# A change to a kernel

A Trainium2 kernel in raw Bass. Each change is traced through the code before it is run; then its result is given, and at the end why.

## The inputs

From the reference program:

~~~python
D_MODEL = 1024
BATCH = 1
SEQ = 256
DEPTH = 1
CHUNK = 64
D_MIX = 2 * D_MODEL
SSD_WIDTH = D_MIX // 2
SSD_HEAD_DIM = 64
SSD_HEADS = SSD_WIDTH // SSD_HEAD_DIM
SSD_GROUPS = 2
SSD_HPG = SSD_HEADS // SSD_GROUPS
SSD_STATE = 128
SSD_CONV = 4
SSD_CONV_CH = SSD_WIDTH + 2 * SSD_GROUPS * SSD_STATE
SC_WIDTH = D_MIX - SSD_WIDTH
SC_GROUP_DIM = 64
SC_GROUPS = SC_WIDTH // SC_GROUP_DIM
SC_CONV = 3
IN_COLS = SSD_WIDTH + SSD_CONV_CH + SSD_HEADS + 3 * SC_WIDTH
N_EXPERT_GROUPS = 4
EXPERTS_PER_GROUP = 8
N_EXPERTS = N_EXPERT_GROUPS * EXPERTS_PER_GROUP
TOP_K_IN_GROUP = 2
D_FF_EXPERT = D_MODEL // 2
EXPERT_BLOCK = 128
EPS = 1e-6
DEPTH_2 = 4
N_MIXERS = 3
N_FOX_LAYERS = (DEPTH_2 + 2) // 3
N_GLA_LAYERS = (DEPTH_2 + 1) // 3
N_GDN_LAYERS = DEPTH_2 // 3
RMS_EPS = 1e-6
FOX_HEADS = 8
FOX_HEAD_DIM = D_MODEL // FOX_HEADS
FOX_WIDTH = FOX_HEADS * FOX_HEAD_DIM
FOX_BLOCK = 128
FOX_FGATE_BIAS = 3.0
FOX_IN_DIM = 4 * FOX_WIDTH + FOX_HEADS
GLA_HEADS = 4
GLA_RANK = 16
def setup_inputs(seed=0):
    out = dict(first_inputs(seed))
    for name, value in second_inputs(seed + 1).items():
        if name != "x":
            out[name + "_2"] = value
    return out
def setup_inputs(seed=0):
    import zlib
    import numpy as np
    out = dict(_drawn_inputs(seed))
    spreads = {}
    factors = {'fox_q_gain_2': 8.0, 'fox_k_gain_2': 8.0, 'gla_o_gain_2': 4.555, 'gdn_o_gain_2': 5.685}
    for name, (base, spread) in spreads.items():
        noise = np.random.default_rng([zlib.crc32(name.encode()), seed]).standard_normal(out[name].shape)
        drawn = base * np.exp(spread * noise) if base else spread * noise
        out[name] = jnp.asarray(drawn.astype(out[name].dtype))
    for name, factor in factors.items():
        out[name] = (out[name] * factor).astype(out[name].dtype)
    return out
~~~

## The kernel

This version passes the check below. Parts that the changes do not touch are left out, as marked.

~~~python
from contextlib import ExitStack
import concourse.bass as bass
from concourse import mybir
F32 = mybir.dt.float32
F32R = mybir.dt.float32r
I32 = mybir.dt.int32
ALU = mybir.AluOpType
ACT = mybir.ActivationFunctionType
AX = mybir.AxisListType
P = 128
T = 256
NT = T // P
D = 1024
KD = D // P
# ... lines 15 to 17 left out
SLOTS = 4
# ... lines 19 to 21 left out
PARTS = 3
SSD_H, SSD_N = 16, 128
SSD_W, SSD_XBC = 1024, 1536
# ... lines 25 to 27 left out
NG, EPG = 4, 8
# ... lines 29 to 35 left out
VEC_A = [("ssd_conv_w", 48), ("ssd_conv_b", 12), ("ssd_norm", 8), ("sc_conv_w", 24), ("sc_norm", 8),
         ("norm_mix", 8), ("norm_ffn", 8), ("fox_q_gain", 2), ("fox_k_gain", 2), ("gla_o_gain", 2),
         ("gla_b_gate", 4), ("gdn_o_gain", 1)]
VEC_B = [("norm_w", 32), ("gdn_conv_w", 64)]
NA = sum(n for _, n in VEC_A)
NB = sum(n for _, n in VEC_B)
VCOL = {}
for _tab, _start in ((VEC_A, 0), (VEC_B, P)):
    for _name, _n in _tab:
        VCOL[_name] = _start
        _start += _n
LAYERS = ["ssd", "fox0", "gla", "gdn", "fox1"]
KINDS = {"ssd": ["channels"] * 11,
# ... lines 49 to 57 left out
OUT_GROUPS = {_l: 2 if _l == "ssd" else 1 for _l in LAYERS}
# ... lines 59 to 66 left out
for _l in LAYERS:
# ... lines 68 to 71 left out
    if _l == "ssd":
# ... lines 73 to 76 left out
for _name, _tiles in (("sc", 8), ("ssd", 8), ("fox0", 16), ("gla", 8), ("gdn_qk", 8), ("gdn_o", 8), ("fox1", 16)):
    ROWN[_name] = (len(ROWN), _n, _tiles)
    _n += _tiles
SOFT_USE = {"ssd": 1, "fox0": 2, "gdn": 3, "fox1": 4}
ROW_USE = {"ssd": 1, "fox0": 2, "gdn": 3, "fox1": 4}
SHARE = {"ssd": 4, "gla": 2}
# ... lines 83 to 91 left out
NORMS = ["ssd", "moe", "fox0", "gla", "gdn", "fox1"]
SPLIT_NORMS = [_n for _n in NORMS if _n != "moe"]
SQS = ["ssd", "moe", "final", "fox0", "gla", "gdn", "fox1"]
# ... lines 95 to 99 left out
def build(nc, x_in, norm_mix, w_in, ssd_conv_w, ssd_conv_b, dt_bias, a_log, d_skip, ssd_norm, sc_conv_w,
          sc_norm, w_out, norm_ffn, w_router_group, w_router_expert, w_gate, w_up, w_down, final_norm,
          norm_w, fox_w_in, fox_b_f, fox_q_gain, fox_k_gain, fox_w_out, gla_w_in, gla_w_gate_up, gla_b_gate,
          gla_o_gain, gla_w_out, gdn_w_in, gdn_conv_w, gdn_a_log, gdn_dt_bias, gdn_o_gain, gdn_w_out, out):
    ctx = ExitStack()
    with ctx:
# ... lines 106 to 109 left out
        ring = sb("ring", [P, SLOTS, SLOT])
# ... lines 111 to 114 left out
        w_h, w_l = sb("w_h", [P, PARTS, UNIT], F32R), sb("w_l", [P, PARTS, UNIT], F32R)
# ... lines 116 to 132 left out
        w_dt = sb("w_dt", [P, KD, SSD_H])
# ... lines 134 to 138 left out
        cols = sb("cols", [16, 8])
        ncols = sb("ncols", [16, 2])
        dsk = sb("dsk", [P, 8])
        heads = sb("heads", [P, 3, 2 * 16])
        rows = sb("rows", [16, 4, T])
# ... lines 144 to 154 left out
        s = {n: sem(n) for n in (
            "x_loaded", "vec_loaded", "small_loaded", "late_loaded", "fnorm_loaded", "out_stored", "ring_used",
            "pool_chain", "ident_ready", "consts_ready",
            "dve_chain", "act_chain", "moe_chain", "pass_chain", "sp_turn",
            "vec_turned", "vec_ready", "cols_ready",
# ... lines 160 to 177 left out
        ready = [sem(f"slot_ready{i}") for i in range(SLOTS)]
# ... lines 179 to 182 left out
        def row_of(r, R, n=P):
            return ident[0:R, r:r + 1].to_broadcast([R, n])
# ... lines 185 to 203 left out
        assert used_floats[0] <= 40 * T
        N_EARLY, N_LATE = 8, 6 + NG
# ... lines 206 to 223 left out
        def slot_value(n):
            return 32 * (n // SLOTS + 1)
# ... lines 226 to 229 left out
                    return s["low_ready"], UNIT_BASE[l] + UNITS * (n - b + 1)
            return s["ring_used"], n - RING_BASE["moe"] + 1
        def unit_of(u):
            for l in LAYERS:
                i, m = (u - UNIT_BASE[l]) // UNITS, (u - UNIT_BASE[l]) % UNITS
                if 0 <= i < PROJ_BLOCKS[l] + 2 * OUT_GROUPS[l]:
                    n = RING_BASE[l] + i
                    w = ring[:, n % SLOTS, :].rearrange("p (c n) -> p c n", n=BLK)
                    if i < PROJ_BLOCKS[l] and KINDS[l][i] == "channels":
                        return n, w[:, :, m * P:(m + 1) * P], P
                    return n, w[:, 2 * m:2 * m + 2, :], BLK
        def part(x, u, width):
            return x[:, u % PARTS, :].rearrange("p (c n) -> p c n", n=width)
        def bank_units(layer, b):
            if KINDS[layer][b // 2] == "channels":
                return UNIT_BASE[layer] + 2 * b + 2
            return UNIT_BASE[layer] + UNITS * (b // 2 + 1)
        def block_halves(w, col):
            v = w[:, col:col + BLK].rearrange("(c p) n -> p c n", p=P)
            return [v[:, 0:4, :], v[:, 4:8, :]]
        up_v = [w.rearrange("(q j) (c p) f -> q c p j f", j=QUAD, p=P) for w in (w_gate, w_up)]
        down_v = w_down.rearrange("(q j) (c p) n -> q c p j n", j=QUAD, p=P)
        def slot_half(i, h):
            return ring[:, i, h * (SLOT // 2):(h + 1) * (SLOT // 2)]
        def moe_halves(i, q, j):
            if j < STEPS_UP:
                return [(slot_half(i, h).rearrange("p (e f) -> p e f", e=QUAD), up_v[h][q, j]) for h in (0, 1)]
            return [(slot_half(i, h).rearrange("p (e f) -> p e f", e=QUAD // 2),
                     down_v[q, j - STEPS_UP][:, 2 * h:2 * h + 2, :]) for h in (0, 1)]
        col_of = {
            "ssd": [SSD_W + BLK * i for i in range(3)] +
                   [SSD_W + SSD_XBC + SSD_H + D + BLK * i for i in range(4)] +
                   [SSD_W + SSD_XBC + SSD_H + BLK * i for i in range(2)] +
                   [BLK * i for i in range(2)],
            "fox0": [BLK * i for i in range(8)], "fox1": [BLK * i for i in range(8)],
            "gla": [BLK * i for i in range(6)],
            "gdn": [BLK * i for i in range(6)],
        }
        w_of = {"ssd": w_in[0], "fox0": fox_w_in[0], "gla": gla_w_in[0], "gdn": gdn_w_in[0], "fox1": fox_w_in[1]}
        wo_of = {"ssd": w_out[0], "fox0": fox_w_out[0], "gla": gla_w_out[0], "gdn": gdn_w_out[0], "fox1": fox_w_out[1]}
        block = ctx.enter_context(nc.Block())
        @block.sync
# ... lines 272 to 291 stand in the diff
            for t in range(NT):
                sp.dma_start(x_res[:, t, :], x_in[0, t * P:(t + 1) * P, :]).then_inc(s["x_loaded"], 16)
            def put(n, halves):
                i = n % SLOTS
                if n >= SLOTS:
                    sp.wait_ge(*released(n - SLOTS))
                for dst, src in halves:
                    sp.dma_start(dst, src).then_inc(ready[i], 16)
# ... lines 300 to 311 stand in the diff
                for i in range(2 * groups):
                    g = groups - 1 - i // 2
                    put_block(RING_BASE[l + "_out"] + i, wo_of[l][g * D:(g + 1) * D, :], BLK * (i % 2))
                if l == "ssd":
                    base = RING_BASE["moe"]
                    for j in range(MOE_STEPS):
                        put(base + j, moe_halves((base + j) % SLOTS, 0, j))
                    with sp.Fori(1, NQ) as q:
                        for j in range(MOE_STEPS):
                            i = (base + j) % SLOTS
                            sp.wait_ge(s["ring_used"], q * MOE_STEPS + (j - SLOTS + 1))
                            sp.sem_inc(s["sp_turn"], 1)
                            for dst, src in moe_halves(i, q, j):
                                sp.dma_start(dst, src).then_inc(ready[i], 16)
                    sp.wait_ge(s["rt_passes"], 1)
                    passes = sp.value_load(count_i[0:1, 0:1], min_val=1, max_val=T // CAP)
                    with sp.If(passes > 1):
                        sp.wait_ge(s["ring_used"], NQ * MOE_STEPS)
                        with sp.Fori(1, passes) as p:
                            with sp.Fori(0, NQ) as q:
                                for j in range(MOE_STEPS):
                                    for dst, src in moe_halves(0, q, j):
                                        sp.dma_start(dst, src).then_inc(ov_ready, 16)
                                    sp.wait_ge(ov_used, (p - 1) * (NQ * MOE_STEPS) + q * MOE_STEPS + (j + 1))
                                    sp.sem_inc(s["sp_turn"], 1)
            for k in range(4):
                n, t = k // 2, k % 2
                sp.wait_ge(s["x_ready"], X_BEFORE["end"] - 3 + k)
                c = slice(n * BLK, (n + 1) * BLK)
                sp.dma_start(out[0, t * P:(t + 1) * P, c], x_res[:, t, c]).then_inc(s["out_stored"], 16)
            sp.wait_ge(s["out_stored"], 16 * 4)
        @block.gpsimd
        def _(pool):
            n = [0]
            def link(ins):
                n[0] += 1
                ins.then_inc(s["pool_chain"], 1)
                pool.wait_ge(s["pool_chain"], n[0])
            link(nc.gpsimd.memset(ident[:], 0.0))
            link(nc.gpsimd.affine_select(out=ident[:], in_=ident[:], compare_op=ALU.not_equal, fill=1.0, base=0,
                                         pattern=[[-1, P]], channel_multiplier=1))
            pool.sem_inc(s["ident_ready"], 1)
# ... lines 354 to 372 left out
            pool.sem_inc(s["consts_ready"], 1)
# ... lines 374 to 379 left out
        def _(act):
# ... lines 381 to 387 left out
            srcs = {"ssd_conv_w": ssd_conv_w, "ssd_conv_b": ssd_conv_b, "ssd_norm": ssd_norm, "sc_conv_w": sc_conv_w,
                    "sc_norm": sc_norm, "norm_mix": norm_mix, "norm_ffn": norm_ffn, "fox_q_gain": fox_q_gain,
                    "fox_k_gain": fox_k_gain, "gla_o_gain": gla_o_gain, "gla_b_gate": gla_b_gate,
                    "gdn_o_gain": gdn_o_gain, "norm_w": norm_w, "gdn_conv_w": gdn_conv_w}
            for tab, dst in zip((VEC_A, VEC_B), staged):
                at = 0
                for name, k in tab:
                    src = srcs[name]
                    flat = src.rearrange("a b c -> (a b c)") if len(src.shape) == 3 else src.rearrange("a b -> (a b)")
                    act.dma_start(dst[at:at + k, :], flat.rearrange("(r p) -> r p", p=P)).then_inc(s["vec_loaded"], 16)
# ... lines 398 to 408 left out
            def high(end):
                for u in range(n_high[0], end):
                    n, w, width = unit_of(u)
                    act.wait_ge(ready[n % SLOTS], slot_value(n))
                    if u >= PARTS:
                        act.wait_ge(s["unit_done"], u - PARTS + 1)
                    af(part(w_h, u, width), w, ACT.Copy).then_inc(s["high_ready"], 1)
                n_high[0] = max(n_high[0], end)
            def layer_start(name):
                if name == "ssd":
# ... lines 419 to 424 left out
                else:
                    half_sum(name, 0)
                    if name != "moe":
                        high(UNIT_BASE[name] + 2)
                    half_sum(name, 1)
                if name not in ("ssd", "moe"):
                    high(UNIT_BASE[name] + 3)
            def out_high(name, pair, src, n=1):
                k = 2 * (pair % 4)
                if pair >= 4:
                    act.wait_ge(s["unit_done"], UNIT_BASE[name + "_out"] + UNITS + pair % 4 + 1)
                af(hnT_h[:, k:k + 2 * n, :], src, ACT.Copy).then_inc(s["out_high"], n)
            def norm_copies(u, col, split=True):
                for b in (0, 2):
                    act.wait_ge(s["turned"], 4 * u + b + 1)
                    for j in (0, 1):
                        i = af(hnT[:, 2 * b + j, :], b2(4 if b and not split else 6)[:, j, :], ACT.Copy,
                               scale=vec[:, col + 2 * b + j:col + 2 * b + j + 1])
                    i.then_inc(s["hnT_act"], 1)
                    if split:
                        act.wait_ge(s["hnT_act"], 2 * u + b // 2 + 1)
                        af(hnT_h[:, 2 * b:2 * b + 2, :], hnT[:, 2 * b:2 * b + 2, :], ACT.Copy).then_inc(s["hnT_high"], 1)
            def copy_bank(layer, b, dst, scale=1.0):
                g = PROJ_BASE[layer] + b
                done = bank_units(layer, b)
                high(min(done + PARTS, UNIT_BASE[layer + "_out"] + PARTS))
                act.wait_ge(s["unit_done"], done)
                af(dst, bank[g % 4][:], ACT.Copy, scale=scale).then_inc(s["proj_copied"], 1)
            def own_copies(layer, banks):
                act.wait_ge(s["proj_copied"], PROJ_BASE[layer] + banks)
            def squares(name, k, src):
                _, before, _ = ROWN[name]
                g = before // 4 + k
                if g >= 2:
                    act.wait_ge(s["sq_summed"], g - 1)
                af(sq[:, g % 2].rearrange("p a b -> p (a b)"), src, ACT.Square).then_inc(s["sq_ready"], 1)
            def silu_z(li, z0, summed):
                act.wait_ge(s["sq_summed"], summed)
                for b in (0, 1):
                    af(sq[:, b].rearrange("p a b -> p (a b)"), cmf[:, (z0 + 4 * b) * T:(z0 + 4 * b + 4) * T],
                       ACT.Tanh).then_inc(s["z_tanh"], 1)
            def softplus_row(k, src, dst, parts):
                act.wait_ge(s["row_arg"], k)
# ... lines 468 to 482 stand in the diff
                copy_bank("ssd", 6 + b, cmf[:, dst[b] * T:(dst[b] + 2) * T], 0.5 if b >= 12 else 1.0)
                if b in (0, 3, 6):
                    k = b // 3
                    act.wait_ge(s["lin_ready"], k + 1)
                    af(vtm[:, 1, :], vtm[:, 0, :], ACT.Tanh).then_inc(s["tanh_ready"], 1)
            for k in range(2):
                act.wait_ge(s["ssd_conv_done"], 3 + k + 1)
                squares("sc", k, cmf[:, (36 + 4 * k) * T:(40 + 4 * k) * T])
            own_copies("ssd", 22)
            silu_z(0, 0, 2)
            act.wait_ge(s["spread_used"], 4)
            out_high("ssd", 0, tiles(36, 8), 4)
            act.wait_ge(s["ssd_dte_arg"], 1)
            af(tok[:, 4, :], tok[:, 4, :], ACT.Exp).then_inc(s["ssd_dte"], 1)
            for i in range(8):
                c, hq = i // 4, i % 4
                act.wait_ge(s["ssd_seg"], i + 1)
                m = hnTf[:, (i % 2) * 512:(i % 2) * 512 + 512]
                if c == 1:
                    ce = hnTf[:, 1024 + (i % 2) * 512:1536 + (i % 2) * 512]
                    if i >= 6:
                        act.wait_ge(s["ssd_y"], i - 1)
                    af(ce, bank[i % 2][:], ACT.Exp)
                af(m, m, ACT.Exp).then_inc(s["ssd_exp"], 1)
            for k in range(2):
                act.wait_ge(s["ssd_yready"], k + 1)
                act.wait_ge(s["z_ready"], 2)
                if k == 0:
                    high(UNIT_BASE["ssd_out"] + UNITS)
                squares("ssd", k, cmf[:, (8 + 4 * k) * T:(12 + 4 * k) * T])
            high(UNIT_BASE["ssd_out"] + 2 * UNITS + PARTS)
            for b in range(4):
                act.wait_ge(s["spread_used"], 4 + b + 1)
                out_high("ssd", 4 + b, tiles(8 + 2 * b, 2))
            high(UNIT_BASE["ssd_out"] + 4 * UNITS)
            layer_start("moe")
            act.dma_start(cmf[:, 40 * T:44 * T], final_norm.rearrange("(a d) -> a d", a=1).to_broadcast([P, D]))\
               .then_inc(s["fnorm_loaded"], 16)
            norm_copies(1, VCOL["norm_ffn"], False)
            act.wait_ge(s["rt_arg"], 1)
            for t in range(NT):
                af(r_eg[:, t, :], r_lg[:, t, 0:NG], ACT.Exp, bias=r_n[:, t, 0:1], accum_out=r_gs[:, t, :])
# ... lines 525 to 548 left out
            def fox(occ, li, name):
                u = NORMS.index(name)
                layer_start(name)
                norm_copies(u, VCOL["norm_w"] + 8 * (0 if occ == 0 else 3))
                softplus_row(SOFT_USE[name], rows[:, 1, :], rows[:, 2, :], 8)
# ... lines 554 to 582 left out
                high(UNIT_BASE[name + "_out"] + 2 * UNITS)
            def gla():
                layer_start("gla")
                norm_copies(NORMS.index("gla"), VCOL["norm_w"] + 8)
# ... lines 587 to 592 left out
                for b in range(4):
                    copy_bank("gla", 4 + b, vtm[:, b % 2, (b // 2) * BLK:(b // 2 + 1) * BLK])
                    if b:
                        act.wait_ge(s["gla_dec"], 1)
                        dst, src, scale = ((20, 16, 1.0), (24, 16, -1.0), (28, 28, 1.0))[b - 1]
                        af(tf(dst, 4), tf(src, 4), ACT.Exp, scale=scale / 16).then_inc(s["gla_exp"], 1)
# ... lines 599 to 613 left out
                high(UNIT_BASE["gla_out"] + 2 * UNITS)
            def gdn():
                layer_start("gdn")
                norm_copies(NORMS.index("gdn"), VCOL["norm_w"] + 16)
                softplus_row(SOFT_USE["gdn"], rows[:, 1, :], rows[:, 2, :], 8)
                act.wait_ge(s["gdn_row_free"], 1)
                af(rows[0:8, 0], bank[5][0:8, T:2 * T], ACT.Exp, scale=-1.0).then_inc(s["gdn_beta_exp"], 1)
# ... lines 621 to 659 left out
                high(UNIT_BASE["gdn_out"] + 2 * UNITS)
# ... lines 661 to 665 left out
        def _(dve):
# ... lines 667 to 701 left out
            def out_low(name, pair, src, n=1):
                k = 2 * (pair % 4)
                dve.wait_ge(s["out_high"], PAIR_BASE[name] + pair + n)
                v.tensor_tensor(hnT_l[:, k:k + 2 * n, :], src, hnT_h[:, k:k + 2 * n, :].bitcast(F32),
                                ALU.subtract).then_inc(s["out_low"], n)
            def moe_norm(col):
                u = NORMS.index("moe")
                for b, src in ((1, 7), (3, 0)):
                    dve.wait_ge(s["turned"], 4 * u + b + 1)
                    for j in (0, 1):
                        i = v.tensor_scalar(hnT[:, 2 * b + j, :], b2(src)[:, j, :],
# ... lines 713 to 718 left out
            def norm(name, col):
                u = NORMS.index(name)
                token_scale(name)
                for t in range(NT):
                    src = vtm if name == "fox0" else x_res
                    v.tensor_scalar(hn[:, t, :], src[:, t, :], ss[:, 4 + t:5 + t], None,
# ... lines 725 to 780 left out
            def conv(src, dst, weights, stride, taps, bias=None):
                n = len(src)
                for d in range(taps):
                    tap = taps - 1 - d
                    for i in range(n):
                        w = vec[:, weights + stride * tap + i:weights + stride * tap + i + 1]
                        if d == 0 and bias is None:
                            x = v.tensor_scalar(dst[i], src[i], w, None, ALU.mult)
                        elif d == 0:
                            x = v.tensor_scalar(dst[i], src[i], w, vec[:, bias + i:bias + i + 1], ALU.mult, ALU.add)
                        else:
                            x = v.scalar_tensor_tensor(out=dst[i][:, d:T], in0=src[i][:, 0:T - d], scalar=w,
# ... lines 793 to 808 left out
            v.tensor_scalar(vec[:, P + 32:P + 96], vec[:, P + 32:P + 96], 0.5, None, ALU.mult).then_inc(s["vec_ready"], 1)
            dve.wait_ge(s["vec_ready"], 1)
            norm("ssd", VCOL["norm_mix"])
# ... lines 812 to 814 left out
            def softplus_args(k, R, src, bias, sign):
                link(v.tensor_scalar(rows[0:R, 0], src, bias, sign, ALU.add, ALU.mult))
                v.scalar_tensor_tensor(out=rows[0:R, 1], in0=rows[0:R, 0], scalar=-1.0, in1=rows[0:R, 0],
                                       op0=ALU.mult, op1=ALU.max).then_inc(s["row_arg"], 1)
                dve.wait_ge(s["row_ln"], k)
            def softplus_tail(R, dst):
                link(v.scalar_tensor_tensor(out=dst, in0=rows[0:R, 0], scalar=0.0, in1=rows[0:R, 2],
                                            op0=ALU.max, op1=ALU.add))
            dve.wait_ge(s["small_done"], 1)
            dve.wait_ge(s["consts_ready"], 1)
            softplus_args(1, 16, bank[5][0:16, 0:T], cols[0:16, 1:2], 1.0)
            softplus_tail(16, rows[0:16, 3])
            link(v.tensor_scalar(rows[0:16, 1], rows[0:16, 3], ncols[0:16, 0:1], None, ALU.mult))
            for c in range(NT):
                x = v.tensor_tensor_scan(rows[0:16, 2, c * P:(c + 1) * P], ones[0:16, :], rows[0:16, 1, c * P:(c + 1) * P],
# ... lines 830 to 834 left out
            for k in range(3):
                dve.wait_ge(s["proj_copied"], 2 * k + 2)
                conv_silu(k, 8 + 4 * k, VCOL["ssd_conv_w"] + 4 * k, 12, VCOL["ssd_conv_b"] + 4 * k,
                          (s["ssd_conv_done"], k + 1))
            for k in range(2):
# ... lines 840 to 842 left out
                link(conv([cm[:, 28 + 4 * k + i, :] for i in range(4)], [cm[:, 36 + 4 * k + i, :] for i in range(4)],
                          VCOL["sc_conv_w"] + 4 * k, 8, 3))
# ... lines 845 to 847 left out
            def sc_out(i, spread):
                return v.scalar_tensor_tensor(out=cm[:, 36 + i, :], in0=spread, scalar=vec[:, VCOL["sc_norm"] + i:VCOL["sc_norm"] + i + 1],
                                              in1=cm[:, 36 + i, :], op0=ALU.mult, op1=ALU.mult)
            xdt = vtm
            for k in range(4):
# ... lines 853 to 855 left out
                dtc = tok[:, 2 + c, 8 * hf:8 * hf + 8].unsqueeze(2).to_broadcast([P, 8, 64])
# ... lines 857 to 869 left out
            v.tensor_tensor(hn[:, 0, :].rearrange("p (h d) -> p h d", d=64), xdt[:, 0, :].rearrange("p (h d) -> p h d", d=64),
                            tok[:, 4, :].unsqueeze(2).to_broadcast([P, 16, 64]), ALU.mult).then_inc(s["ssd_xdte"], 1)
            silu_z(0, 0)
            out_low("ssd", 0, tiles(36, 8), 4)
# ... lines 874 to 877 left out
            for i in range(8):
# ... lines 879 to 891 left out
                gm = tf(28, 2)[:, (2 * c + g) * P:(2 * c + g + 1) * P].unsqueeze(1).to_broadcast([P, 4, P])
                if c == 1:
                    ce = hnTf[:, 1024 + (i % 2) * 512:1536 + (i % 2) * 512].rearrange("p (a b) -> p a b", b=P)
                    v.tensor_tensor(ce, ce, cm[:, 18 + g, P:T].unsqueeze(1).to_broadcast([P, 4, P]), ALU.mult)
                v.tensor_tensor(m4, m4, gm, ALU.mult).then_inc(s["ssd_m"], 1)
            for k in range(2):
                dve.wait_ge(s["ssd_y"], 4 + 2 * k + 2)
                for i in range(4 * k, 4 * k + 4):
                    x = v.scalar_tensor_tensor(out=cm[:, 8 + i, :], in0=cm[:, 8 + i, :], scalar=dsk[:, i:i + 1],
# ... lines 901 to 904 left out
            def ssd_out(i, spread):
                return v.scalar_tensor_tensor(out=cm[:, 8 + i, :], in0=spread, scalar=vec[:, VCOL["ssd_norm"] + i:VCOL["ssd_norm"] + i + 1],
                                              in1=cm[:, 8 + i, :], op0=ALU.mult, op1=ALU.mult)
            rownorm("ssd", 2, 1.0 / BLK, ssd_out, ("ssd", 4, 8))
            add_projection(0)
            moe_norm(VCOL["norm_ffn"])
# ... lines 911 to 915 left out
            def rank(x, n, limit, dst):
                c1, c2 = (c[:, 0:NT * n * n].rearrange("p (t i j) -> p t i j", t=NT, i=n) for c in (r_c1, r_c2))
                other = x.unsqueeze(2).to_broadcast([P, NT, n, n])
                own = x.unsqueeze(3).to_broadcast([P, NT, n, n])
                v.tensor_tensor(c1, other, own, ALU.is_gt)
                link(v.tensor_tensor(c2, other, own, ALU.is_equal))
                link(v.tensor_tensor(c2, c2, earlier[:, 0:n, 0:n].unsqueeze(1).to_broadcast([P, NT, n, n]), ALU.mult))
# ... lines 923 to 928 left out
            in_group = r_gsel.unsqueeze(3).to_broadcast(grid)
# ... lines 930 to 934 left out
            v.tensor_tensor(r_mask.rearrange("p t (g e) -> p t g e", g=NG), r_sel.unsqueeze(2).to_broadcast(grid),
# ... lines 936 to 943 left out
            link(v.tensor_tensor(r_ex, r_ex, r_sum[:, :, 2:3].to_broadcast([P, NT, EPG]), ALU.mult))
            link(v.tensor_tensor(r_gate[:, :, 0:NE].rearrange("p t (g e) -> p t g e", g=NG),
                                 r_ex.unsqueeze(2).to_broadcast(grid), in_group, ALU.mult))
# ... lines 947 to 956 left out
            iota4 = iota[:].unsqueeze(1).to_broadcast([P, QUAD, CAP])
            def select_tokens(q):
                for t in range(NT):
                    place = r_pm[:, t, bass.ds(q * QUAD, QUAD)].unsqueeze(2).to_broadcast([P, QUAD, CAP])
                    x = v.tensor_tensor(m_S[:, t, :].rearrange("p (e c) -> p e c", e=QUAD), iota4, place, ALU.is_equal)
                x.then_inc(s["moe_sel"], 1)
            def gathered(g):
                dve.wait_ge(s["moe_gath"], g + 1)
                for half in (0, 1):
                    gain = vec[:, VCOL["norm_ffn"] + 4 * half:VCOL["norm_ffn"] + 4 * half + 4]
                    x = v.tensor_tensor(m_xg[:, 4 * half:4 * half + 4, :], b4(5 + half)[:],
                                        gain.unsqueeze(2).to_broadcast([P, 4, P]), ALU.mult)
                x.then_inc(s["moe_xg"], 1)
            def dve_quad(q, it, g):
                dve.wait_ge(s["moe_sel"], g + 1)
                for t in range(NT):
                    gate = r_gate[:, t, bass.ds(q * QUAD, QUAD)].unsqueeze(2).to_broadcast([P, QUAD, CAP])
# ... lines 974 to 1023 left out
            def fox(occ, li, name):
                norm(name, VCOL["norm_w"] + 8 * (0 if occ == 0 else 3))
                dve.wait_ge(s["small_done"], li + 1)
                softplus_args(SOFT_USE[name], FOX_H, bank[5][0:FOX_H, 0:T], cols[0:FOX_H, 2 + occ:3 + occ], -1.0)
                softplus_tail(FOX_H, rows[0:FOX_H, 1])
                link(v.tensor_tensor_scan(rows[0:FOX_H, 3], ones[0:FOX_H, 0:1].to_broadcast([FOX_H, T]), rows[0:FOX_H, 1], 0.0, ALU.mult, ALU.subtract))
                v.tensor_scalar(rows[0:FOX_H, 2], rows[0:FOX_H, 3], -1.0, None, ALU.mult).then_inc(s["row_ready"], 1)
                dve.wait_ge(s["row_turned"], ROW_USE[name])
                link(v.tensor_copy(tok[:, 5:7, 0:FOX_H], bank[5][:, T:T + 16].rearrange("p (a b) -> p a b", a=2)))
                def qk_out(i, spread):
                    gain = VCOL["fox_q_gain"] + occ if i < 8 else VCOL["fox_k_gain"] + occ
# ... lines 1035 to 1039 left out
                qcol = VCOL["fox_q_gain"] + occ
# ... lines 1041 to 1044 left out
                def logits(h):
                    dve.wait_ge(s["fox_s"], occ * FOX_H + h + 1)
                    src = bank[f_banks[h % 3]]
                    v.scalar_tensor_tensor(out=f_l[h % 2][:, 0:P], in0=src[:, 0:P], scalar=tok[:, 5, h:h + 1],
                                           in1=negmask[:, 1, :], op0=ALU.add, op1=ALU.add)
                    link(v.scalar_tensor_tensor(out=f_l[h % 2][:, P:3 * P], in0=src[:, P:3 * P],
# ... lines 1051 to 1075 left out
            def ones_free(R, n):
                return ones[0:R, 0:1].to_broadcast([R, n])
            def gla():
                norm("gla", VCOL["norm_w"] + 8)
                dve.wait_ge(s["small_done"], 3)
                v.tensor_copy(rows[0:16, 0], bank[5][0:16, 0:T]).then_inc(s["gla_low"], 1)
                dve.wait_ge(s["gla_gate"], 1)
                for h in range(GLA_H):
                    x = v.tensor_scalar(cm[:, 16 + h, :], b2(4 + h // 2)[:, h % 2, :],
                                        vec[:, VCOL["gla_b_gate"] + h:VCOL["gla_b_gate"] + h + 1], -1.0, ALU.add, ALU.mult)
# ... lines 1086 to 1096 left out
                v.tensor_tensor(tiles(28, 4, 64), cum[:, :, 63:64].to_broadcast([P, 16, 64]), cum,
# ... lines 1098 to 1107 left out
                for k in (0, 1):
                    x = v.tensor_tensor(tiles(24 + 2 * k, 2, P), b4(k), upper64[:].unsqueeze(1).to_broadcast([P, 4, P]),
# ... lines 1110 to 1130 left out
                def out(i, spread):
                    gain = VCOL["gla_o_gain"] + i % 2
# ... lines 1133 to 1136 left out
            def gdn():
                norm("gdn", VCOL["norm_w"] + 16)
                dve.wait_ge(s["small_done"], 4)
                softplus_args(SOFT_USE["gdn"], 8, bank[5][0:8, 0:T], cols[0:8, 5:6], 1.0)
                softplus_tail(8, rows[0:8, 3])
                v.tensor_scalar(rows[0:8, 1], rows[0:8, 3], ncols[0:8, 1:2], None, ALU.mult).then_inc(s["gdn_row_free"], 1)
                dve.wait_ge(s["gdn_row_free"], 1)
                for c in range(NT):
                    x = v.tensor_tensor_scan(rows[0:8, 2, c * P:(c + 1) * P], ones[0:8, :], rows[0:8, 1, c * P:(c + 1) * P],
                                             0.0, ALU.mult, ALU.add)
                dve.wait_ge(s["gdn_beta_exp"], 1)
                link(v.tensor_scalar(rows[0:8, 0], rows[0:8, 0], 1.0, None, ALU.add))
                v.reciprocal(rows[0:8, 0], rows[0:8, 0]).then_inc(s["row_ready"], 1)
                def gdn_conv(k):
                    dve.wait_ge(s["proj_copied"], PROJ_BASE["gdn"] + 2 * k + 2)
                    conv_silu(3 + k, 4 * k, VCOL["gdn_conv_w"] + 4 * k, 16, None, (s["gdn_conv_done"], k + 1))
# ... lines 1153 to 1169 left out
                for k in range(4):
                    c, hf = k // 2, k % 2
                    dve.wait_ge(s["gdn_xt"], k + 1)
                    v.tensor_tensor(vtm[:, c, hf * BLK:(hf + 1) * BLK].rearrange("p (h d) -> p h d", h=4), b4(k % 2),
                                    tok[:, 2 + c, 4 * hf:4 * hf + 4].unsqueeze(2).to_broadcast([P, 4, P]),
# ... lines 1175 to 1179 left out
                for dst, b, col in ((g_kdec, 2, 4), (g_kbg, 3, 5)):
                    x = v.tensor_tensor(dst.rearrange("p (h r d) -> p h r d", h=4, r=2), b4(b).unsqueeze(2).to_broadcast([P, 4, 2, P]),
                                        tok[:, col, 0:8].rearrange("p (h r) -> p h r", r=2).unsqueeze(3).to_broadcast([P, 4, 2, P]),
# ... lines 1183 to 1185 left out
                for c in range(NT):
                    for hf in (0, 1):
# ... lines 1188 to 1197 left out
                        v.tensor_tensor(g_km[hf], b4(b[1])[:, 0:2, :], slower[:].unsqueeze(1).to_broadcast([P, 2, P]), ALU.mult)
                        link(v.tensor_tensor(g_qm[hf], b4(b[1])[:, 2:4, :], upper[:].unsqueeze(1).to_broadcast([P, 2, P]), ALU.mult))
# ... lines 1200 to 1209 left out
                    for hf in (0, 1):
                        dve.wait_ge(s["gdn_q_ready"], 12 * c + hf + 1)
                        v.tensor_tensor(g_R[hf].rearrange("p (h d) -> p h d", h=4), g_Q[hf].rearrange("p (h d) -> p h d", h=4),
                                        ident[:].unsqueeze(1).to_broadcast([P, 4, P]), ALU.add).then_inc(s["gdn_r_ready"], 1)
                    for j in range(6):
# ... lines 1215 to 1221 left out
                        if j < 2:
                            v.tensor_tensor(pairs(g_qkk[2 * c + j]), pairs(g_dt[j]), g_qm[j].unsqueeze(2).to_broadcast([P, 2, 2, P]),
                                            ALU.mult)
                            if c == 1:
                                v.tensor_tensor(pairs(g_qd[j]), pairs(g_qd[j]),
                                                cm[:, 2 * j:2 * j + 2, P:T].unsqueeze(2).to_broadcast([P, 2, 2, P]), ALU.mult)
# ... lines 1228 to 1244 left out
                def out(i, spread):
                    gain = VCOL["gdn_o_gain"]
# ... lines 1247 to 1255 left out
        def _(pe):
# ... lines 1257 to 1272 left out
            def normed(name):
                u = NORMS.index(name)
                pe.wait_ge(s["hnT_act"], 2 * u + 2)
                pe.wait_ge(s["hnT_dve"], 2 * u + 2)
            def split_ready(name):
                pe.wait_ge(s["hnT_split"], 2 * SPLIT_NORMS.index(name) + 2)
# ... lines 1279 to 1288 left out
            def project(name, first, end):
                for i in range(first, end):
                    kind = KINDS[name][i]
                    for m in range(UNITS):
                        u, g = UNIT_BASE[name] + UNITS * i + m, PROJ_BASE[name] + 2 * i
                        if m == 0 and g >= 4:
                            pe.wait_ge(s["proj_copied"], g - 3)
                        if m == (2 if kind == "channels" else 0) and g >= 4:
                            pe.wait_ge(s["proj_copied"], g - 2)
                        pe.wait_ge(s["low_ready"], u + 1)
                        if kind == "channels":
                            wh, wl = part(w_h, u, P), part(w_l, u, P)
                            for k in range(KD):
                                x = products(b2((g + m // 2) % 4)[:, m % 2, :], (wh[:, k, :], wl[:, k, :]),
                                             (hnT_h[:, k, :], hnT_l[:, k, :]), k == 0, k == KD - 1)
                        else:
                            wh, wl = part(w_h, u, BLK), part(w_l, u, BLK)
                            for t in range(NT):
                                for j in (0, 1):
                                    k, tt = 2 * m + j, slice(t * P, (t + 1) * P)
                                    x = products(bank[(g + t) % 4][:], (hnT_h[:, k, tt], hnT_l[:, k, tt]),
                                                 (wh[:, j, :], wl[:, j, :]), k == 0, k == KD - 1)
                        x.then_inc(s["unit_done"], 1)
# ... lines 1312 to 1318 left out
                        pe.wait_ge(s["sq_ready"], g + 1)
                    for t in range(NT):
                        x = mm(bank[SUM_BANK][:, t * R:(t + 1) * R], sq[:, g % 2, i % 4, t * P:(t + 1) * P], pick(i),
                               start=(i == 0 and t == 0), stop=(i == n - 1 and t == NT - 1), skip_group_check=True)
                    if i % 4 == 3:
                        x.then_inc(s["sq_summed"], 1)
            def spread(name, R, pick):
                r, _, n = ROWN[name]
                pe.wait_ge(s["rownorm_ready"], r + 1)
                for b in range(n // 2 // SHARE.get(name, 1)):
                    g = SPREAD_BASE[name] + b
                    if g >= 2:
                        pe.wait_ge(s["spread_used"], SPREAD_END[g - 2])
                    for j in (0, 1):
                        picked = pick(2 * b + j)
                        m = P // len(picked)
                        for i, head in enumerate(picked):
                            for t in range(NT):
                                a = t * R + head
                                x = mm(b2(6 + g % 2)[m * i:m * i + m, j, t * P:(t + 1) * P],
                                       heads[:, 1, a:a + 1].to_broadcast([P, m]), ident[:], start=True, stop=True)
                    x.then_inc(s["spread_done"], 1)
            def out_projection(name, groups=None):
                for g in (range(OUT_GROUPS[name]) if groups is None else groups):
                    for n in (0, 1):
                        if name == "ssd" and g == 0 and n == 1:
                            pe.wait_ge(s["ssd_yready"], 1)
                        for m in range(UNITS):
                            u = UNIT_BASE[name + "_out"] + UNITS * (2 * g + n) + m
                            if n == 0:
                                pe.wait_ge(s["out_low"], PAIR_BASE[name] + 4 * g + m + 1)
                            pe.wait_ge(s["low_ready"], u + 1)
                            wh, wl = part(w_h, u, BLK), part(w_l, u, BLK)
                            for t in range(NT):
                                for j in (0, 1):
                                    k, tt = 2 * m + j, slice(t * P, (t + 1) * P)
                                    x = products(bank[t + 2 * n][:], (hnT_h[:, k, tt], hnT_l[:, k, tt]),
                                                 (wh[:, j, :], wl[:, j, :]), g == 0 and k == 0,
                                                 g == OUT_GROUPS[name] - 1 and k == KD - 1)
                            x.then_inc(s["unit_done"], 1)
            pe.wait_ge(s["ident_ready"], 1)
            pe.wait_ge(s["vec_loaded"], 16 * (len(VEC_A) + len(VEC_B)))
# ... lines 1361 to 1373 stand in the diff
                x = tr(bank[5][:, T + 16 * k:T + 16 * k + 16], rows[0:16, 2 + k // 2, c * P:(c + 1) * P], ident[0:16, 0:16])
            x.then_inc(s["row_turned"], 1)
            project("ssd", 3, 11)
            pe.wait_ge(s["ssd_conv_done"], 3)
            pe.wait_ge(s["proj_copied"], 22)
            for k in range(4):
                c, hf = k // 2, k % 2
                if k >= 2:
                    pe.wait_ge(s["ssd_xt_used"], k - 1)
                for j in range(4):
                    x = tr(b4(k % 2)[:, j, :], cm[:, 8 + 4 * hf + j, c * P:(c + 1) * P], ident[:])
                x.then_inc(s["ssd_xt_done"], 1)
                if k == 1:
                    sum_squares("sc", 16, lambda i: colsel64[:, i, :])
            pe.wait_ge(s["col_ready"], 1)
            for g in range(2):
                tr(b4(3)[:, g, :], cm[:, 16 + g, 0:P], ident[:])
            mm(bank[3][:, 2 * P:2 * P + 16], row_of(P - 1, P), tok[:, 0, :], start=True, stop=True)
            for j in range(4):
                c, g = j // 2, j % 2
                x = mm(b4(2)[:, j, :], cm[:, 16 + g, c * P:(c + 1) * P], cm[:, 18 + g, c * P:(c + 1) * P], start=True, stop=True)
            x.then_inc(s["ssd_g_done"], 1)
            spread("sc", 16, lambda i: [2 * i, 2 * i + 1])
            pe.wait_ge(s["ssd_xdte"], 1)
            pe.wait_ge(s["spread_used"], 4)
            for g in range(2):
                x = mm(bank[6 + g][:], tiles(30, 1, P)[:, g, :], hn[:, 0, g * BLK:(g + 1) * BLK], start=True, stop=True)
            x.then_inc(s["ssd_state"], 1)
            def ssd_spread(i):
                c, hq = i // 4, i % 4
                if i >= 2:
                    pe.wait_ge(s["ssd_exp"], i - 1)
                for j in range(4):
                    x = mm(b4(i % 2)[:, j, :], row_of(4 * hq + j, 16), rows[0:16, 2, c * P:(c + 1) * P], start=True, stop=True)
                x.then_inc(s["ssd_bc"], 1)
            pe.wait_ge(s["ssd_xt_used"], 4)
            ssd_spread(0)
            for i in range(8):
                c, hq = i // 4, i % 4
                if i < 7:
                    ssd_spread(i + 1)
                pe.wait_ge(s["ssd_m"], i + 1)
# ... lines 1416 to 1426 left out
            out_projection("ssd", [0])
            pe.wait_ge(s["ssd_yready"], 2)
            sum_squares("ssd", 2, lambda i: column(i // 4, 2))
            spread("ssd", 2, lambda i: [i])
            out_projection("ssd", [1])
# ... lines 1432 to 1439 left out
            normed("moe")
            pe.wait_ge(s["late_loaded"], 16 * N_LATE)
# ... lines 1442 to 1501 left out
            def ring_slot(q, j):
                i = (base + j) % SLOTS
                pe.wait_ge(ready[i], q * (32 * MOE_STEPS // SLOTS) + slot_value(base + j))
# ... lines 1505 to 1517 left out
            def turn_rows(use, name, pairs):
                pe.wait_ge(s["row_ready"], use)
                for k, (src, R) in enumerate(pairs):
                    x = tr(bank[5][:, T + R * k:T + R * k + R], src, ident[0:R, 0:R])
                x.then_inc(s["row_turned"], 1)
            def fox(occ, li, name):
                norm(name)
                normed(name)
                small(bank[5][0:FOX_H, 0:T], w_f[:, occ])
                split_ready(name)
                project(name, 0, 2)
                turn_rows(ROW_USE[name], name, [(rows[0:FOX_H, 3, t * P:(t + 1) * P], FOX_H) for t in range(NT)])
                for k in range(4):
                    project(name, 2 + k, 3 + k)
                    sum_squares(name, 16, lambda i: column(i, 16), [k])
                project(name, 6, 7)
                spread(name, 16, lambda i: [i])
                project(name, 7, 8)
                pe.wait_ge(s["proj_copied"], PROJ_BASE[name] + 16)
                pe.wait_ge(s["qk_ready"], occ + 1)
                def scores(h):
# ... lines 1539 to 1542 left out
                    for t, (a, b) in enumerate(((0, P), (P, 3 * P))):
                        mm(bank[f_banks[h % 3]][:, a:b], q[:, t * P:(t + 1) * P], kk[:, 0:b - a], start=True, stop=False)
                        x = mm(bank[f_banks[h % 3]][:, a:b], row_of(h, FOX_H), rows[0:FOX_H, 2, 0:b - a], start=False, stop=True)
# ... lines 1546 to 1567 left out
            def gla():
                norm("gla")
                normed("gla")
                small(bank[5][0:16, 0:T], w_low)
                split_ready("gla")
                project("gla", 0, 1)
                pe.wait_ge(s["gla_low"], 1)
                for h in range(GLA_H):
                    x = mm(b2(4 + h // 2)[:, h % 2, :], w_gup[:, h * P:(h + 1) * P], rows[0:16, 0], start=True, stop=True)
                x.then_inc(s["gla_gate"], 1)
                project("gla", 1, 6)
# ... lines 1579 to 1618 left out
            def gdn():
                norm("gdn")
                normed("gdn")
                small(bank[5][0:8, 0:T], w_ab[:, :, 0:8], last=False)
                small(bank[5][0:8, T:2 * T], w_ab[:, :, 8:16])
                split_ready("gdn")
                project("gdn", 0, 2)
                turn_rows(ROW_USE["gdn"], "gdn", [(rows[0:8, r, t * P:(t + 1) * P], 8) for r in (2, 0) for t in range(NT)])
                project("gdn", 2, 3)
                pe.wait_ge(s["col_ready"], 2)
                mm(bank[5][:, T + 32:T + 40], row_of(P - 1, P), tok[:, 0, 0:8], start=True, stop=True).then_inc(s["gdn_last"], 1)
                project("gdn", 3, 4)
                project("gdn", 4, 5)
                sum_squares("gdn_qk", 8, lambda i: column(i, 8), [0])
                project("gdn", 5, 6)
# ... lines 1634 to 1652 left out
                def decays(c, hf):
                    b, cc = g_banks[hf], slice(c * P, (c + 1) * P)
                    for j in range(4):
                        mm(b4(b[0])[:, j, :], row_of(4 * hf + j, 8), rows[0:8, 2, cc], start=True, stop=True)
# ... lines 1657 to 1729 left out
_INS = ["x", "norm_mix", "w_in", "ssd_conv_w", "ssd_conv_b", "dt_bias", "a_log", "d_skip", "ssd_norm", "sc_conv_w",
# ... lines 1731 to 1750 left out
~~~

## The check

Each version is built for the chip and then run in the instruction-level simulator with its race detector on. The run must end, and the outputs must be finite and agree with the reference within bounds. A version can fail by a data race, a semaphore race, a deadlock, NaN or inf, wrong values, a read of memory that it has not written, or a refusal by the build. The simulator fills memory that was never written with NaN and refuses most reads of bytes that still belong to an earlier tile.

## Change 1, to the kernel above

~~~diff
--- before.py
+++ after.py
@@ -272,20 +272,13 @@
         def _(sp):
             def by_chunks(w):
                 return w.rearrange("(c p) n -> p c n", p=P)
-            early = ((w_dt[:], by_chunks(w_in[0][:, SSD_W + SSD_XBC:SSD_W + SSD_XBC + SSD_H])),
-                     (cols[0:16, 0:1], a_log.rearrange("a h -> h a")), (cols[0:16, 1:2], dt_bias.rearrange("a h -> h a")),
-                     (cols[0:8, 2:4], fox_b_f.rearrange("a h -> h a")),
-                     (cols[0:8, 4:5], gdn_a_log.rearrange("a h -> h a")),
-                     (cols[0:8, 5:6], gdn_dt_bias.rearrange("a h -> h a"))) + tuple(
-                (dsk[64 * h:64 * h + 64, :], d_skip[0].rearrange("(i two) -> two i", two=2)[h:h + 1, :].to_broadcast([64, 8]))
-                for h in (0, 1))
             late = ((w_f[:, 0], by_chunks(fox_w_in[0][:, 4 * D:4 * D + FOX_H])),
                     (w_f[:, 1], by_chunks(fox_w_in[1][:, 4 * D:4 * D + FOX_H])),
                     (w_low[:], by_chunks(gla_w_in[0][:, 3 * D:3 * D + 16])),
                     (w_ab[:], by_chunks(gdn_w_in[0][:, 3 * D:3 * D + 16])),
                     (w_rt[:, :, 0:NG], by_chunks(w_router_group[0])), (w_gup[:], gla_w_gate_up[0])) + tuple(
                 (w_rt[:, :, NG + EPG * g:NG + EPG * (g + 1)], by_chunks(w_router_expert[0, g])) for g in range(NG))
-            assert len(early) == N_EARLY and len(late) == N_LATE
+            assert len(late) == N_LATE
             def load_small(loads, done):
                 for dst, src in loads:
                     sp.dma_start(dst, src, allow_slow_non_contiguous=True).then_inc(done, 16)
@@ -300,12 +293,9 @@
             def put_block(n, w, col):
                 halves = block_halves(w, col)
                 put(n, [(slot_half(n % SLOTS, h).rearrange("p (c n) -> p c n", c=4), halves[h]) for h in (0, 1)])
-            sp.wait_ge(s["vec_loaded"], 16 * (len(VEC_A) + len(VEC_B)))
             for l in LAYERS:
                 for i, col in enumerate(col_of[l]):
-                    if l == "ssd" and i == 1:
-                        load_small(early, s["small_loaded"])
-                    if l == "ssd" and i == SLOTS:
+                    if l == "ssd" and i == SLOTS + 2:
                         load_small(late, s["late_loaded"])
                     put_block(RING_BASE[l] + i, w_of[l], col)
                 groups = wo_of[l].shape[0] // D
@@ -468,15 +458,28 @@
                 link(af(dst[0:parts], src[0:parts], ACT.Exp, scale=-1.0))
                 af(dst[0:parts], dst[0:parts], ACT.Ln, bias=1.0).then_inc(s["row_ln"], 1)
             layer_start("ssd")
+            def by_chunks(w):
+                return w.rearrange("(c p) n -> p c n", p=P)
+            early = ((w_dt[:], by_chunks(w_in[0][:, SSD_W + SSD_XBC:SSD_W + SSD_XBC + SSD_H])),
+                     (cols[0:16, 0:1], a_log.rearrange("a h -> h a")), (cols[0:16, 1:2], dt_bias.rearrange("a h -> h a")),
+                     (cols[0:8, 2:4], fox_b_f.rearrange("a h -> h a")),
+                     (cols[0:8, 4:5], gdn_a_log.rearrange("a h -> h a")),
+                     (cols[0:8, 5:6], gdn_dt_bias.rearrange("a h -> h a"))) + tuple(
+                (dsk[64 * h:64 * h + 64, :], d_skip[0].rearrange("(i two) -> two i", two=2)[h:h + 1, :].to_broadcast([64, 8]))
+                for h in (0, 1))
+            assert len(early) == N_EARLY
+            for dst, src in early:
+                act.dma_start(dst, src, allow_slow_non_contiguous=True).then_inc(s["small_loaded"], 16)
+            act.wait_ge(s["vec_ready"], 1)
+            norm_copies(0, VCOL["norm_mix"])
+            high(PARTS)
             act.wait_ge(s["small_loaded"], 16 * N_EARLY)
             af(ncols[0:16, 0:1], cols[0:16, 0:1], ACT.Exp)
             af(ncols[0:8, 1:2], cols[0:8, 4:5], ACT.Exp).then_inc(s["cols_ready"], 1)
-            act.wait_ge(s["vec_ready"], 1)
-            norm_copies(0, VCOL["norm_mix"])
-            high(PARTS)
-            softplus_row(1, rows[:, 1, :], rows[:, 2, :], 16)
             for b in range(6):
                 copy_bank("ssd", b, cmf[:, (8 + 2 * b) * T:(10 + 2 * b) * T])
+                if b == 1:
+                    softplus_row(1, rows[:, 1, :], rows[:, 2, :], 16)
             dst = [28 + 2 * i for i in range(4)] + [36 + 2 * i for i in range(4)] + [20 + 2 * i for i in range(4)] + \
                   [2 * i for i in range(4)]
             for b in range(16):
@@ -1361,13 +1364,14 @@
             tr(bank[5][:, 0:NA], cm[0:NA, 0, 0:P], ident[0:NA, 0:NA]).then_inc(s["vec_turned"], 1)
             tr(bank[5][:, P:P + NB], cm[0:NB, 1, 0:P], ident[0:NB, 0:NB]).then_inc(s["vec_turned"], 1)
             norm("ssd")
+            normed("ssd")
+            pe.wait_ge(s["consts_ready"], 1)
+            split_ready("ssd")
+            project("ssd", 0, 1)
             pe.wait_ge(s["small_loaded"], 16 * N_EARLY)
-            normed("ssd")
             pe.wait_ge(s["vec_ready"], 1)
             small(bank[5][0:16, 0:T], w_dt)
-            pe.wait_ge(s["consts_ready"], 1)
-            split_ready("ssd")
-            project("ssd", 0, 3)
+            project("ssd", 1, 3)
             pe.wait_ge(s["row_ready"], 1)
             for k in range(4):
                 c = k % 2
~~~

### Trace

1. Diff in order.
 - SP: `early` removed (w_dt, cols, dsk) and the assert trimmed to `late`.
 - SP: `sp.wait_ge(s["vec_loaded"], ...)` removed, the early load call removed, the late load moved from `i == SLOTS` to `i == SLOTS + 2`.
 - ACT: `by_chunks`, `early` and eight `act.dma_start` on `small_loaded` added after `layer_start("ssd")`; the `vec_ready` wait, `norm_copies(0)` and `high(PARTS)` now stand before the `small_loaded` wait and the two Exp into ncols with `cols_ready`.
 - ACT: `softplus_row(1, ...)` moved from before the copy loop to after `copy_bank("ssd", 1, ...)`.
 - PE: `normed`, `consts_ready`, `split_ready` and `project("ssd", 0, 1)` moved before the `small_loaded` wait and `small(bank[5][0:16, 0:T], w_dt)`; then `project("ssd", 1, 3)`.

2. Names and counts. `early` holds w_dt, four more pairs for cols before the tuple ends (a_log, dt_bias, fox_b_f, gdn_a_log, gdn_dt_bias make five), and two for dsk: 1 + 5 + 2 = 8 = `N_EARLY`. All `small_loaded` increments come from ACT: 8 * 16 = 128, and both waits ask for 128, the full total. No partial count is waited on, so the Trainium skill's warning in the DMA page about intermediate values does not bite. `load_small` stays defined for `late`. The loop rebinds `dst` and `src` in ACT's function; `dst` is assigned again before `dst[b]` is read. The operands, ranges and slow flag are those of the removed lines, and SP and ACT are both HWDGE queues by the same page.

3. The removed SP wait on `vec_loaded`. Could it have protected bytes that the ring loads overwrite? The first puts, n = 0..3, write `ring` slots 0..3. The staged vectors are read by PE as `cm[0:NA, 0, 0:P]` and `cm[0:NB, 1, 0:P]`, which is cm and not ring. PE keeps its own `pe.wait_ge(s["vec_loaded"], 16 * (len(VEC_A) + len(VEC_B)))`. The removed wait only delayed SP, and x_res is written beforehand without it either way.

4. The late load. `late` now follows put(5) on SP. put(4) and put(5) wait for the release of slots 0 and 1, low_ready 4 and 8 when UNITS is 4. The first printed consumer waits `late_loaded` at 16 * N_LATE after `normed("moe")`, far after block 1. Nothing that releases blocks 0 and 1 depends on `late`, so the delay makes no cycle.

5. PE's block 0 before the small product. `project("ssd", 0, 1)` runs units 0 to 3, g = 0, into banks 0 and 1; no proj_copied wait, since g < 4. It reads hnT_h and hnT_l, covered by `split_ready`, and w_h and w_l, covered by low_ready 1 to 4. `small` writes bank 5, after `vec_ready`, so DVE has finished with the turned vectors there. w_dt is covered by `small_loaded` at 128. hnT is covered by `normed`.

6. Can unit 3 be reached? ACT's `high(PARTS)` makes units 0, 1, 2. Next ACT waits for `small_loaded`, needing only its own DMAs, issued before. Then copy_bank 0: done = 2, `high(5)`: unit 3 waits unit_done >= 1, unit 4 waits unit_done >= 2. PE supplies these from units 0 and 1. Unit 3's high part is made; then ACT waits unit_done 2 and copies bank 0, while PE writes bank 1 for units 2 and 3. Different banks.

7. Who makes the low parts, and can that engine be held behind small_done? If DVE made them, and only three before `softplus_args`, PE would wait for low_ready 4 while DVE waited for small_done 1. The printed DVE code interleaves no call for the low parts of the weights with its work in any layer, whereas ACT has a `high` call in each phase. The Pool lines after `consts_ready` are left out. The printed lines therefore do not name the writer with certainty; they contain no DVE step that posts `low_ready`, so no cycle can be shown here. This stays the chief unseen dependency.

8. ACT's softplus after bank 1. copy_bank 1: done = 4, `high(7)`: unit 5 waits 3, unit 6 waits 4; all from block 0. Then `act.wait_ge(s["row_arg"], 1)`. DVE's `softplus_args(1, ...)` waits small_done 1 and consts_ready. PE gives small_done straight after block 0, needing vec_ready and small_loaded only. So row_arg arrives, ACT posts row_ln, DVE goes on. PE meanwhile can run units 4 to 6 and stops at unit 7 until ACT resumes with copy_bank 2, whose high range ends at 9: unit 7 waits unit_done 5 and unit 8 waits 6. PE delivers both.

9. Middle and last trips. Block 2 has g = 4: proj_copied 1 and 2 were posted by the copies before softplus. copy_bank 5: done = 12, high to 15; unit 14 waits unit_done 12. PE reaches 12 at the end of `project("ssd", 1, 3)` without needing row_ready. Only then does PE wait row_ready 1, which DVE posts after the softplus chain. DVE's convolution waits for proj_copied 2 come after that chain, and banks 0 and 1 are copied already. No cycle.

10. cols_ready moved behind vec_ready. Does DVE wait for cols_ready before posting vec_ready? That would lock with ACT. The waiting line is not printed. Printed order is vec scaling with `vec_ready`, `norm("ssd")`, then three left-out lines, then softplus, and after it the first printed read of ncols. The first need for ncols is after the norm; no printed line puts it earlier. ACT's norm_copies depend on PE's turned and DVE's norm, both ahead of that first need. At `softplus_args`, cols[0:16, 1:2] is landed through small_loaded, PE and small_done.

11. Bank 5 and rows. DVE reads bank[5][0:16, 0:T] after small_done; PE's next bank 5 write is the row turn behind row_ready. While DVE reads, PE works in banks 0 to 3. rows 1 and 2 keep their row_arg and row_ln handshake, and ACT's two instructions stay joined by `link`. dsk is first read after the scan output, long past small_done.

12. Weighing. Riskiest new order: PE unit 3 before small, with ACT's softplus after bank 1. Its ACT side is closed by `high(min(done + PARTS, ...))` in copy_bank 0, and row_arg by small_done after block 0. The remaining doubt is the unprinted low-part writer and cols_ready wait; either, placed badly, would deadlock, yet nothing printed places it so. The forecast is a pass, with deadlock as the alternative.

Verdict before the run: it passes the check (chance of passing: 85 in 100).

### Result

The version passed the check. It also gave the right result on a Trainium2 chip.

## Why change 1 passed

A near version deadlocked:

~~~text
DeadlockException: Deadlock detected!
simulate(): machine quiescent with 55 timeline(s) still parked — deadlock:
  core 0 I-1058: parked on SemWait { wait: SyncWait { sync_type: semaphore, id: 144, ant_name: Some("row_arg"), wait_mode: sem_ge_imm, wait_value: Some(1), wait_reg: None }, receive_overhead_ns: 8 }
  core 0 I-2388: parked on SemWait { wait: SyncWait { sync_type: semaphore, id: 132, ant_name: Some("small_done"), wait_mode: sem_ge_imm, wait_value: Some(1), wait_reg: None }, receive_overhead_ns: 11 }
[cut]
~~~

From that version to this one:

~~~diff
--- before.py
+++ after.py
@@ -477,7 +477,8 @@
             af(ncols[0:16, 0:1], cols[0:16, 0:1], ACT.Exp)
             af(ncols[0:8, 1:2], cols[0:8, 4:5], ACT.Exp).then_inc(s["cols_ready"], 1)
-            softplus_row(1, rows[:, 1, :], rows[:, 2, :], 16)
             for b in range(6):
                 copy_bank("ssd", b, cmf[:, (8 + 2 * b) * T:(10 + 2 * b) * T])
+                if b == 1:
+                    softplus_row(1, rows[:, 1, :], rows[:, 2, :], 16)
             dst = [28 + 2 * i for i in range(4)] + [36 + 2 * i for i in range(4)] + [20 + 2 * i for i in range(4)] + \
                   [2 * i for i in range(4)]
~~~

The place most likely to break was PE's block 0, now ahead of `small`. `project("ssd", 0, 1)` needs `low_ready` up to unit 4 of the count (units 0 to 3), while ACT's `high(PARTS)` with `PARTS = 3` makes only units 0 to 2. Unit 3's high part comes from `copy_bank("ssd", 0, ...)`, whose `high(min(done + PARTS, ...))` reaches 5.

In the near version `softplus_row(1, ...)` stood before the copy loop. ACT then parked on `act.wait_ge(s["row_arg"], 1)`. DVE posts `row_arg` only in `softplus_args`, behind `dve.wait_ge(s["small_done"], 1)`; PE reaches `small` only after unit 3, which ACT had not made. The message shows both waits, `row_arg` >= 1 and `small_done` >= 1; PE's own wait is cut, so its parking on `low_ready` is likely, not printed.

The added `if b == 1:` keeps it right: ACT completes `high(5)` and `high(7)` and both bank copies, needing `unit_done` at most 4, all from block 0. PE finishes block 0 during these copies and goes on to `small`, after which `row_arg` arrives. The deciding rule comes from the code: each engine's program order combined with these semaphore waits.

The trace in hindsight. Steps 6 and 8 decided it: unit 3 from copy_bank 0, and softplus only after bank 1, with counts 5, 7 and 4 recounted correctly.

Step 2 miscounts on the way: it says four more pairs for cols, but there are five, as its own list and its sum of 8 show.

Step 9 is not false, but it states more than is printed: "row_ready 1, which DVE posts after the softplus chain" is given as fact, while the posting line for ssd is left out; its place near the scan can only be inferred.

Steps 7 and 10 rested on left-out lines: the writer of the low parts and the wait on `cols_ready`. The pass settles, for the simulator, that neither closes a cycle; the chip run gave the right result too. Step 12 named the order at risk, though not that softplus before the loop locks.

To carry over. When a projection is moved ahead of the product that releases another engine's wait, count how many weight units the feeding engine prepares before it enters a wait depending on that product; with fewer than the projection needs, the engines lock.
